# A change to a kernel

A Trainium2 kernel in Tile. Each change is traced through the code before it is run; then its result is given, and at the end why.

## The inputs

From the reference program:

~~~python
D_MODEL = 1024
BATCH = 1
SEQ = 512
DEPTH = 1
HEAD_DIM = 64
ROPE_THETA = 10000.0
NORM_EPS = 1e-6
NEG_INF = -1e30
DIFF_HEADS = 4
DIFF_V_DIM = 2 * HEAD_DIM
DIFF_WIDTH = DIFF_HEADS * DIFF_V_DIM
Q_BLOCK = 128
NSA_HEADS = 8
NSA_KV_GROUPS = 2
NSA_HEADS_PER_GROUP = NSA_HEADS // NSA_KV_GROUPS
NSA_WIDTH = NSA_HEADS * HEAD_DIM
KV_COLS = NSA_KV_GROUPS * HEAD_DIM
CMP_BLOCK = 32
CMP_STRIDE = 16
CMP_HIDDEN = 4 * HEAD_DIM
SLC_BLOCK = 64
SLC_TOPK = 16
WINDOW = 512
NSA_Q_BLOCK = 64
N_BRANCHES = 3
MIX_WIDTH = DIFF_WIDTH + NSA_WIDTH
IN_COLS = 2 * DIFF_HEADS * 2 * HEAD_DIM + DIFF_WIDTH + NSA_WIDTH + 6 * KV_COLS + NSA_HEADS * N_BRANCHES
D_FF = ((8 * D_MODEL + 3 * 256 - 1) // (3 * 256)) * 256
DEPTH_2 = 2
N_EVEN = (DEPTH_2 + 1) // 2
N_ODD = DEPTH_2 // 2
D_CONV_A = D_MODEL // 2
N_FOX_HEADS = (D_MODEL // 2) // HEAD_DIM
D_FOX = N_FOX_HEADS * HEAD_DIM
SHORT_CONV_WIDTH = 3
CONFORMER_CONV_WIDTH = 31
BLOCK_Q = 128
_FF_RAW = -(-8 * D_MODEL // 3)
OFF_GB = 0
def setup_inputs(seed=0):
    out = dict(first_inputs(seed))
    for name, value in second_inputs(seed + 1).items():
        if name != "x":
            out[name + "_2"] = value
    return out
def setup_inputs(seed=0):
    import zlib
    import numpy as np
    out = dict(_drawn_inputs(seed))
    spreads = {}
    factors = {'lambda_q2': 8.0,
     'k_cmp_pos': 8.0,
     'b_pw1_2': 5.798,
     'b_dw_2': 3.237,
     'ln_b_2': 6.635,
     'b_pw2_2': 3.814}
    for name, (base, spread) in spreads.items():
        noise = np.random.default_rng([zlib.crc32(name.encode()), seed]).standard_normal(out[name].shape)
        drawn = base * np.exp(spread * noise) if base else spread * noise
        out[name] = jnp.asarray(drawn.astype(out[name].dtype))
    for name, factor in factors.items():
        out[name] = (out[name] * factor).astype(out[name].dtype)
    return out
~~~

## The kernel

This version passes the check below. Parts that the changes do not touch are left out, as marked.

~~~python
from contextlib import ExitStack
from itertools import chain
import numpy as np
import concourse.bass as bass
import concourse.tile as tile
from concourse import mybir
from concourse._compat import with_exitstack
F32 = mybir.dt.float32
F32R = mybir.dt.float32r
BF16 = mybir.dt.bfloat16
AF = mybir.ActivationFunctionType
ALU = mybir.AluOpType
AX = mybir.AxisListType.X
MUL, ADD, SUB = ALU.mult, ALU.add, ALU.subtract
P = 128
S = 512
D = 1024
KC = D // P
DFF = 2816
NH = DFF // P
THIRDS = ((0, 8), (8, 8), (16, 6))
EPS = 1e-6
LN_EPS = 1e-5
NEG = -1e30
NC = 31
TAPS = 31
DQ, DK, DV, NQ, CK, CV, SK, SV, WK, WV, GT = (
    0, 512, 1024, 1536, 2048, 2176, 2304, 2432, 2560, 2688, 2816)
GB2, GC2, XA2, Q2, K2, V2, F2 = 0, 512, 1024, 1536, 2048, 2560, 3072
def _unit_list():
# ... lines 31 to 36 left out
    for l in range(3):
        u += [(n, l, j) for j in range(NH) for n in ("fg", "fu")]
        u += [("fd", l, t, m) for t in range(3) for m in range(KC)]
    u += [("in2", n, c) for n in ("q", "k", "gb", "gc", "xa") for c in range(4)]
    u += [("vf", i) for i in range(3)] + [("v2", i) for i in range(2)]
    u += [("wo2", k, m) for k in range(2) for m in range(4)]
    u += [("p1a", c) for c in range(8)] + [("p1g", c) for c in range(8)]
    u += [("p2", c) for c in range(8)]
    return {k: i for i, k in enumerate(u)}
UNITS = _unit_list()
COLS = {}
def _col(name, n):
    COLS[name] = (sum(w for _, w in COLS.values()), n)
# ... lines 50 to 52 left out
_col("b_pw1", 16)
_col("w_dw", 8 * TAPS)
_col("w_short", 12)
_col("subln", 1)
# ... lines 57 to 59 left out
NCOLS = sum(w for _, w in COLS.values())
CONST = {}
for _n, _w in (("causal", 128), ("tri", 128), ("bm", 4), ("rowok", 16), ("cmpmask", 512),
               ("cos", 512), ("sin", 512)):
    CONST[_n] = (sum(w for _, w in CONST.values()), _w)
NCONST = sum(w for _, w in CONST.values())
NPT1 = 1
L1_WANT = (0.5,) * 17 + (0.9,)
L2_WANT = (2.5,)
TURN = 1
KD = 15
NPE = (7,) * 5 + (16, 16, 12)
NPOOL = (11,) * 5 + (8, 8, 8)
NSUM = 6
NLATE = 5
CB = 9
NDIAG = max(NPE)
@with_exitstack
def kernel_body(ctx: ExitStack, tc: tile.TileContext, xT, cols_d, const_d, cw2_d, wts, outT):
    nc = tc.nc
    from concourse.masks import make_identity
    ctx.enter_context(tc.manual_schedule(engines={mybir.EngineType.PE}))
    constp = ctx.enter_context(tc.tile_pool(name="const", bufs=1))
    blkp = ctx.enter_context(tc.tile_pool(name="blk", bufs=12))
    rawp = ctx.enter_context(tc.tile_pool(name="raw", bufs=3))
    whp = ctx.enter_context(tc.tile_pool(name="wh", bufs=3))
    tmpp = ctx.enter_context(tc.tile_pool(name="tmp", bufs=7))
    smp = ctx.enter_context(tc.tile_pool(name="sm", bufs=8))
    statp = ctx.enter_context(tc.tile_pool(name="stat", bufs=2))
    accp = ctx.enter_context(tc.tile_pool(name="accp", bufs=1))
    dramp = ctx.enter_context(tc.tile_pool(name="dram", bufs=1, space=bass.MemoryType.DRAM))
    psum = ctx.enter_context(tc.tile_pool(name="psb", bufs=5, space=bass.MemoryType.PSUM))
    psum_s = ctx.enter_context(tc.tile_pool(name="pss", bufs=3, space=bass.MemoryType.PSUM))
    def blk(dt=F32):
        return blkp.tile([P, 4, S], dt, name="B", tag="B")
    def tmp(dt=F32):
        return tmpp.tile([P, S], dt, name="t", tag="t")
    def small(n=16):
        return smp.tile([P, n], F32, name="sm", tag="sm%d" % n)
    def bank(tag="b"):
        return psum.tile([P, S], F32, name=tag, tag="b")
    def sbank():
        return psum_s.tile([P, S], F32, name="s", tag="s")
    FULL = slice(0, S)
    HALF = (slice(0, S // 2), slice(S // 2, S))
    cols = constp.tile([P, NCOLS], F32, name="cols")
    gain0 = constp.tile([P, 8], F32, name="gain0")
    nc.sync.dma_start(out=gain0, in_=cols_d[:, 0:8])
    ident = constp.tile([P, P], F32, name="ident")
    make_identity(nc, ident)
    identb = constp.tile([P, P], BF16, name="identb")
    nc.gpsimd.tensor_copy(identb, ident)
    ones = constp.tile([P, P], F32, name="ones")
    nc.gpsimd.memset(ones, 1.0)
    mhalf = constp.tile([P, 4], F32, name="mhalf")
    nc.gpsimd.memset(mhalf, -0.5)
    maskn = constp.tile([P, P], BF16, name="maskn")
    maskp = constp.tile([P, P], BF16, name="maskp")
    tri = constp.tile([P, P], F32, name="tri")
    def col(name, i=0, n=1):
        o = COLS[name][0] + i
        return cols[:, o:o + n]
    wpools = [whp]
    wcount = [0]
    def wload(key, n=1024, lo=None, pool=None):
        raw = rawp.tile([P, 1024], F32, name="raw", tag="raw")
        nc.sync.dma_start(out=raw[:, :n], in_=wts[UNITS[key], :, :n])
        if pool is None:
            pool = wpools[wcount[0] % len(wpools)]
            wcount[0] += 1
        if pool is blkp:
            t = blk(F32R).rearrange("p c t -> p (c t)")
            hi, lw = t[:, 0:1024], t[:, 1024:2048]
        else:
            hi = pool.tile([P, 1024], F32R, name="whi", tag="whi")
            lw = pool.tile([P, 1024], F32R, name="wlo", tag="wlo")
        nc.scalar.activation(hi[:, :n], raw[:, :n], AF.Copy)
        (lo or nc.vector).tensor_tensor(lw[:, :n], raw[:, :n], hi[:, :n].bitcast(F32), op=SUB)
        return hi, lw
    def mm3(out, terms, start=True, stop=True):
        n = len(terms)
        for k, (ah, al, bh, bl) in enumerate(terms):
            nc.tensor.matmul(out, al, bh, start=start and k == 0, stop=False)
            nc.tensor.matmul(out, ah, bl, start=False, stop=False)
            nc.tensor.matmul(out, ah, bh, start=False, stop=stop and k == n - 1)
    class Act:
        def __init__(self, nch=8):
            self.h = [blk(F32R) for _ in range((nch + 3) // 4)]
            self.l = [blk(F32R) for _ in range((nch + 3) // 4)]
        def hi(self, c, ts=FULL):
            return self.h[c // 4][:, c % 4, ts]
        def lo(self, c, ts=FULL):
            return self.l[c // 4][:, c % 4, ts]
        def put(self, c, src, scale=None, ts=FULL):
            hi, lo = self.hi(c, ts), self.lo(c, ts)
            if scale is None:
                nc.scalar.activation(hi, src, AF.Copy)
                nc.vector.tensor_tensor(lo, src, hi.bitcast(F32), op=SUB)
            else:
                nc.scalar.activation(hi, src, AF.Copy, scale=scale)
                nc.vector.scalar_tensor_tensor(lo, src, scale, hi.bitcast(F32), op0=MUL, op1=SUB)
    def unit_mm(ps, w, act, k0, nk, woff=0, start=True, stop=True, ts=FULL):
        hi, lo = w
        mm3(ps, [(hi[:, woff + j * P:woff + (j + 1) * P], lo[:, woff + j * P:woff + (j + 1) * P],
                  act.hi(k0 + j, ts), act.lo(k0 + j, ts)) for j in range(nk)], start, stop)
    def unit_gen(ps, w, act, nk=KC, k0=0, woff=0, step=1, ts=FULL):
        for j in range(0, nk, step):
            n = min(step, nk - j)
            unit_mm(ps, w, act, k0 + j, n, woff + j * P, j == 0, j + n == nk, ts)
            yield 0.65 * n * (ts.stop - ts.start) / S
    def token_gen(ps, act, i, wv, step, n):
        for k in range(0, KC, 2):
            token_mm(ps, act, i, wv, step, n, (k, k + 1))
            yield 0.65 * n / 256
    def run(gen):
        for _ in gen:
            pass
    class Weave:
        def __init__(self, fill):
            self.fill = fill
            self.credit = 0.0
            self.over = False
        def want(self, t):
            self.credit += t
            while self.credit > 0 and not self.over:
                c = next(self.fill, None)
                if c is None:
                    self.over = True
                else:
                    self.credit -= c
        def until(self, cond):
            while not cond() and not self.over:
                c = next(self.fill, None)
                if c is None:
                    self.over = True
                else:
                    self.credit -= c
    class Start:
        def __init__(self, keys, pools):
            self.w = [wload(k, pool=p) for k, p in zip(keys, pools)]
            self.ps = None
        def step(self, act, k, ts):
            if self.ps is None:
                self.ps = [bank("mm") if n < 3 else sbank() for n in range(len(self.w))]
            for w, ps in zip(self.w, self.ps):
                o = slice(k * P, (k + 1) * P)
                mm3(ps[:, ts], [(w[0][:, o], w[1][:, o], act.hi(k, ts), act.lo(k, ts))], k == 0, k == KC - 1)
    class Stat:
        def __init__(self):
            self.acc = accp.tile([P, S], F32, name="acc", tag="acc")
            self.n = {}
            self.extra = [[], []]
        def add(self, src, ts=FULL, last=False):
            key = ts.start, ts.stop
            if last:
# ... lines 215 to 226 left out
            if ts == FULL:
                self.n["any"] = 1
    def colsum(srcs, tiles=range(4)):
        ps = sbank()
        for i in tiles:
            for k, s in enumerate(srcs):
                nc.tensor.matmul(ps[:, i:i + 1], s[:, i * P:(i + 1) * P], ones[:, 0:1],
                                 start=k == 0, stop=k == len(srcs) - 1)
        return ps
    def bcast(src, tiles=range(4)):
        ps = sbank()
        for i in tiles:
            nc.tensor.transpose(ps[:, i * P:(i + 1) * P], src[:, i:i + 1].to_broadcast([P, P]), ident)
        return ps
    class Rstd:
        def __init__(self, stat):
            self.stat = stat
            self.rc = statp.tile([P, 4], F32, name="rc", tag="rc")
            self.R = statp.tile([P, S], F32, name="R", tag="R")
        def one(self, h):
            t = slice(2 * h, 2 * h + 2)
            ps = colsum([self.stat.acc] + self.stat.extra[h], range(2 * h, 2 * h + 2))
            ms = small(4)
            nc.vector.tensor_scalar(ms[:, t], ps[:, t], 1.0 / D, EPS, op0=MUL, op1=ADD)
            nc.gpsimd.tensor_tensor(self.rc[:, t], ms[:, t], mhalf[:, t], op=ALU.pow)
        def two(self, h):
            pr = bcast(self.rc, range(2 * h, 2 * h + 2))
            nc.scalar.activation(self.R[:, HALF[h]], pr[:, HALF[h]], AF.Copy)
        def within(self, gen, n1, n2):
            n = 0
            for _ in gen:
                n += 1
                if n == n1:
                    self.one(0)
                    self.one(1)
                if n == n2:
                    self.two(0)
                    self.two(1)
# ... lines 265 to 270 left out
        def post(c, h):
            ts = HALF[h]
            x = xs[c // 4][:, c % 4, ts]
            t = tmp()
            nc.vector.scalar_tensor_tensor(t[:, ts], f[c // 4][:, c % 4, ts], col(gpost, c), rs.R[:, ts],
                                           op0=MUL, op1=MUL)
            (nc.gpsimd if c % 2 else nc.vector).tensor_tensor(x, x, t[:, ts], op=ADD)
            if gpre:
                act.put(c, x, scale=col(gpre, c), ts=ts)
                st.add(x, ts)
            else:
                nc.sync.dma_start(out=outT[c * P:(c + 1) * P, ts], in_=x)
        def go(c, h):
            if gpre:
                start.step(act, c, HALF[h])
# ... lines 286 to 314 left out
    def out_first(key, kh, act, f, lo=None):
        for mp in range(4):
            w = wload((key, kh, mp), lo=lo)
            for mi in range(2):
                m = mp * 2 + mi
                ps = bank("mm")
                yield from unit_gen(ps, w, act, 4, 0, mi * 512)
                nc.scalar.activation(f[m // 4][:, m % 4, :], ps, AF.Copy)
    def out_second(key, kh, act, f, xs, gpost, gpre, start_keys, start_pools, pre_keys, last=iter(())):
        fst = Stat()
        tail = []
# ... lines 326 to 334 left out
        def add(ps, m, ts):
            fm = f[m // 4][:, m % 4, ts]
            nc.vector.tensor_tensor(fm, ps[:, ts], fm, op=ADD)
            fst.add(fm, ts, last=m == 7)
# ... lines 339 to 343 left out
                def unit(ts, m=mp * 2 + mi, mi=mi, w=w):
                    ps = bank("mm")
                    yield from unit_gen(ps[:, ts], w, act, 4, 0, mi * 512, ts=ts)
                    add(ps, m, ts)
                tail.append(lambda h, unit=unit: unit(HALF[h]))
        return transition(tail, fst, f, xs, gpost, gpre, start_keys, start_pools, pre_keys)
    dscr = dramp.tile([8, 2, P, NDIAG * P], F32, name="dscr")
    def diag_jobs(pool):
        wsp = pool.tile([P, 2, 8 * TAPS], F32R, name="wsp")
# ... lines 353 to 366 left out
    def ffn(l, xs, start, act, st, gpost, gpre, start_keys, start_pools, pre_keys=None, extra=None):
        rs = Rstd(st)
        R = rs.R
        wys = ExitStack()
        wyp = wys.enter_context(tc.tile_pool(name="wy", bufs=1))
# ... lines 372 to 375 left out
        def pair(j):
            res = []
            for n in ("fg", "fu"):
                w = pre.pop((n, l, j), None) or wload((n, l, j))
                ps = bank("mm")
                yield from unit_gen(ps, w, act, step=2)
                res.append(ps)
            pairs[j] = res
# ... lines 384 to 410 left out
                def down(ts, m=m, w=w, hid=hid, nj=nj, t=t):
                    ps = bank("mm")
                    yield from unit_gen(ps[:, ts], w, hid, nj, ts=ts)
                    fm = f[m // 4][:, m % 4, ts]
                    if t == 0:
                        nc.scalar.activation(fm, ps[:, ts], AF.Copy)
                    else:
                        nc.vector.tensor_tensor(fm, ps[:, ts], fm, op=ADD)
                    if t == 2:
                        fst.add(fm, ts, last=m == 7)
# ... lines 421 to 427 left out
    class PT:
        def __init__(self, pool, i):
            self.h = pool.tile([P, 1408], F32R, name="pth%d" % i)
            self.l = pool.tile([P, 1408], F32R, name="ptl%d" % i)
            for t in (self.h, self.l):
                nc.gpsimd.memset(t[:, 0:P].bitcast(F32), 0.0)
        AV = ((0, 640, 512, 0), (1, 256, 384, 128), (2, 1152, 256, 256), (3, 0, 256, 256))
        def fill(self, p):
            def piece(parts, off):
                ps = bank("pt")
                for n, (i, kb) in enumerate(parts):
                    nc.tensor.transpose(ps[:, n * P:(n + 1) * P], p[i][:, kb * P:(kb + 1) * P], ident)
                n = len(parts) * P
                nc.scalar.activation(self.h[:, off:off + n], ps[:, :n], AF.Copy)
                nc.vector.tensor_tensor(self.l[:, off:off + n], ps[:, :n], self.h[:, off:off + n].bitcast(F32), op=SUB)
            piece([(i, 0) for i in range(4)], 640)
            piece([(3, 3), (1, 1), (2, 1), (3, 1)], P)
            piece([(2, 2), (3, 2)], 1152)
        def av(self, out, passes, start, stop):
            n = 0
            for kb, off, w, q0 in self.AV:
                for lhs, which in passes:
                    rhs = (self.h if which == "h" else self.l)[:, off:off + w]
                    nc.tensor.matmul(out[:, q0:], lhs(kb), rhs, start=start and n == 0,
                                     stop=stop and n == 4 * len(passes) - 1)
                    n += 1
    def scores(q, k1, k2, i, mask):
        n = (i + 1) * P
        w = max(256, n)
        ps = sbank()
        ql = q[:, i * P:(i + 1) * P]
        nc.tensor.matmul(ps[:, :w], ql, k1[:, :w], start=True, stop=False)
        nc.tensor.matmul(ps[:, :w], ql, k2[:, :w], start=False, stop=False)
        nc.tensor.matmul(ps[:, i * P:n], identb, mask, start=False, stop=True)
        return ps, n
    def rows(ppool):
        p = ppool.tile([P, 1280], F32, name="p", tag="p")
        return [p[:, o:o + n] for o, n in ((0, 128), (128, 256), (384, 384), (768, 512))]
    def softmax_rows(ppool, q, k1, k2):
        nm, sm = small(4), small(4)
        ps_ = rows(ppool)
        for i in range(4):
            s, n = scores(q, k1, k2, i, maskn)
            nc.vector.tensor_reduce(nm[:, i:i + 1], s[:, :n], axis=AX, op=ALU.max, negate=True)
            nc.scalar.activation(ps_[i], s[:, :n], AF.Exp, bias=nm[:, i:i + 1], accum_out=sm[:, i:i + 1])
        return ps_, sm
    def fold_halves(av, dst):
        t = tmp()
        nc.scalar.activation(t[0:64], av[64:128], AF.Copy)
        nc.vector.tensor_tensor(dst, av[0:64], t[0:64], op=ADD)
    def token_mm(ps, act, i, wv, step, n, ks=range(KC)):
        mm3(ps, [(act.hi(k)[:, i * P:(i + 1) * P], act.lo(k)[:, i * P:(i + 1) * P],
                  wv[k // step][0][:, (k % step) * n:(k % step) * n + n],
                  wv[k // step][1][:, (k % step) * n:(k % step) * n + n]) for k in ks],
            ks[0] == 0, ks[-1] == KC - 1)
    def pipeline(units, fil, want, hooks={}):
# ... lines 484 to 501 left out
        return tail
    def adv(gen, n=1):
        for _ in range(n):
            next(gen, None)
    with ExitStack() as es:
        l1 = es.enter_context(tc.tile_pool(name="l1", bufs=1))
        xs0 = [blk() for i in range(2)]
        cR = l1.tile([P, S], F32, name="cR")
        sR = l1.tile([P, S], F32, name="sR")
        con = blk().rearrange("p c t -> p (c t)")[:, 0:788]
        bm = l1.tile([P, 4], F32, name="bm")
        rowok = l1.tile([P, 16], F32, name="rowok")
        cmpb = l1.tile([P, S], BF16, name="cmpb")
        def xload(c):
            nc.sync.dma_start(out=xs0[c // 4][:, c % 4, :], in_=xT[c * P:(c + 1) * P, :])
# ... lines 517 to 539 left out
        rc, R = rs.rc, rs.R
        nc.vector.tensor_tensor(cR, cR, R, op=MUL)
        nc.vector.tensor_tensor(sR, sR, R, op=MUL)
        def cst(name):
            o, n = CONST[name]
            return con[:, o:o + n]
# ... lines 546 to 551 left out
        def proj(key, lo=None):
            w = wload(key, lo=lo)
            ps = bank("mm")
            unit_mm(ps, w, act, 0, KC)
            return ps
        def rope_gen(name, q, lo=None):
            ws = [wload(("in1", name + n), lo=lo) for n in "AB"]
            ps = []
            for w in ws:
                ps.append(bank("mm"))
                yield from unit_gen(ps[-1], w, act)
            scr[name] = rope_pair(name, q, ps)
        scr = {}
        def rope_pair(name, q, AB):
            A, B = AB
# ... lines 567 to 577 left out
            d = dramp.tile([4, P, S], F32, name="scr_" + name)
# ... lines 579 to 581 left out
        def load_rows(d, order):
            t = blk(F32R)
            for n, i in enumerate(order):
                nc.sync.dma_start(out=t[32 * n:32 * n + 32].bitcast(F32),
                                  in_=d[i].rearrange("(m r) t -> r m t", m=4))
            return t
        def load_q(d):
            return load_rows(d, (0, 1, 2, 3))
        def load_k(d):
            return load_rows(d, (0, 1, 2, 3)), load_rows(d, (2, 3, 0, 1))
        VC = [l1.tile([P, 4, P], F32R, name="vc%d" % g) for g in range(2)]
        PC = [[l1.tile([P, S], F32R, name="pc%d%d" % (g, i)) for i in range(2)] for g in range(2)]
        gates = l1.tile([P, 4, 24], F32, name="gates")
        nlam = l1.tile([P, 1], F32, name="nlam")
        sub8 = l1.tile([P, 1], F32, name="sub8")
        ptp = es.enter_context(tc.tile_pool(name="pt1", bufs=1))
        pp = es.enter_context(tc.tile_pool(name="p1", bufs=2))
        PTs = [PT(ptp, i) for i in range(NPT1)]
        npt = [0]
        def next_pt():
            npt[0] += 1
            return PTs[npt[0] % len(PTs)]
        KA, KB = load_k(rope_pair("ks", False, start.ps[0:2]))
        Q = [load_q(rope_pair("nq0", True, pq))]
        VV = blk(F32R)
# ... lines 607 to 617 left out
        nc.scalar.activation(z, z, AF.Exp, scale=-1.0)
# ... lines 619 to 621 left out
        cp = cpp.enter_context(tc.tile_pool(name="cmp", bufs=1))
# ... lines 623 to 643 left out
        cw2 = cp.tile([P, 2, 2, 64], F32, name="cw2")
# ... lines 645 to 659 left out
        def compress(s):
# ... lines 661 to 668 left out
            for w4 in range(4):
                raw = rawp.tile([P, 1024], F32, name="raw", tag="raw")
# ... lines 671 to 687 left out
            hT = cp.tile([P, 2, 62], F32, name="hT%d" % s)
# ... lines 689 to 709 left out
            else:
                for g in range(2):
                    rep = cp.tile([P, 2, P], F32, name="rep%d" % g)
# ... lines 713 to 719 left out
                    vt = cp.tile([P, P], F32R, name="vt%d" % g)
# ... lines 721 to 762 left out
        def dv_gen(c):
            if not dvt:
                dvt.extend((blk(F32R), blkx.tile([P, 4, S], F32R, name="dvl")))
            wv = [wload(("dv", c, i), lo=gp) for i in range(2)]
            for i in range(4):
                ps = bank("mm")
                yield from token_gen(ps[:, 0:256], act, i, wv, 4, 256)
                dh = dvt[0][:, i, c * 256:(c + 1) * 256]
                nc.scalar.activation(dh, ps[:, 0:256], AF.Copy, scale=rc[:, i:i + 1])
                nc.vector.scalar_tensor_tensor(dvt[1][:, i, c * 256:(c + 1) * 256], ps[:, 0:256], rc[:, i:i + 1],
                                               dh.bitcast(F32), op0=MUL, op1=SUB)
# ... lines 774 to 798 left out
        blkx = es.enter_context(tc.tile_pool(name="blkx", bufs=1))
# ... lines 800 to 805 left out
            def __init__(self, g, hh, src):
                self.g, self.hh, self.src = g, hh, src
# ... lines 808 to 823 left out
            def turn(self):
                self.pt = next_pt()
                self.pt.fill(self.p)
# ... lines 827 to 844 left out
        def load_d(i):
            qk[i] = (load_q(scr["dq%d" % i]),) + load_k(scr["dk%d" % i])
        class DiffUnit:
            def __init__(self, hd):
                self.hd = hd
# ... lines 850 to 870 left out
            def turn(self):
                self.pt = next_pt()
                self.pt.fill(self.p)
# ... lines 874 to 897 left out
        def out_gen():
            f1.extend(blk() for _ in range(2))
            yield from out_first("wo1", 1, mixn, f1, lo=gp)
# ... lines 901 to 904 left out
        def load_first():
            fills[0].want(100)
            load_d(0)
        last = pipeline(units, lambda k: fills[0 if k < KD else 1 if k < 17 else 2], L1_WANT,
                 {KD: load_first, 17: lambda: load_d(1)})
        for _ in range(2):
# ... lines 911 to 914 left out
    wxp = ctx.enter_context(tc.tile_pool(name="wx", bufs=3))
    starts = (wxp, wxp, wxp, whp)
    wpools.append(wxp)
    def reload_x(src):
        xs = [blk() for _ in range(2)]
        for i in range(2):
            nc.sync.dma_start(out=xs[i], in_=src[i * 512:(i + 1) * 512, :].rearrange("(c p) t -> p c t", p=P))
        return xs
    def ffn_keys(l):
        return [(n, l, j) for j in range(2) for n in ("fg", "fu")]
    def ffn_pre(l):
        return [((n, l, 2), 1024) for n in ("fg", "fu")]
    xs = reload_x(xT)
    start, act, st = out_second("wo1", 0, mixd, f, xs, "attn_post", "ffn_pre", ffn_keys(0), starts, ffn_pre(0), last)
    with tc.tile_pool(name="wsp", bufs=1) as wsp:
# ... lines 930 to 932 left out
    with ExitStack() as es:
        xd = dramp.tile([D, S], F32, name="xd")
        for i in range(2):
            nc.sync.dma_start(out=xd[i * 512:(i + 1) * 512, :].rearrange("(c p) t -> p c t", p=P), in_=xs[i])
        l2 = es.enter_context(tc.tile_pool(name="l2", bufs=1))
        ptp = es.enter_context(tc.tile_pool(name="pt2", bufs=1))
        pp = es.enter_context(tc.tile_pool(name="p2", bufs=2))
        rs = Rstd(st)
        rc, R = rs.rc, rs.R
        def proj2(key, lo=None):
            w = wload(key, lo=lo)
            ps = bank("mm")
            yield from unit_gen(ps, w, act)
            return ps
        fl = l2.tile([P, 4, 8], F32, name="fl")
        def v_gen(wv, n, step):
            V = blk(F32R)
# ... lines 950 to 962 left out
        def split2(c, ps, sc, dsts):
            t = tmp()
            nc.vector.tensor_tensor(t, ps, R, op=MUL)
            H, L = tmp(F32R), tmp(F32R)
            nc.scalar.activation(H, t, AF.Copy, scale=sc)
            nc.vector.scalar_tensor_tensor(L, t, sc, H.bitcast(F32), op0=MUL, op1=SUB)
            for a in range(2):
                r = slice(64 * a, 64 * a + 64)
                for dst, (u, v) in zip(dsts, ((H, L), (L, H))):
                    nc.sync.dma_start(out=dst[0:64, 2 * (c % 2) + a, :].bitcast(F32), in_=u[r].bitcast(F32))
                    nc.sync.dma_start(out=dst[64:128, 2 * (c % 2) + a, :].bitcast(F32), in_=v[r].bitcast(F32))
        QF, KF = [blk(F32R)], [(blk(F32R), blk(F32R))]
        vg = v_gen([pre.pop(("vf", i), None) or wload(("vf", i), n, pool=whp) for i, n in enumerate((792, 792, 528))],
                   264, 3)
        def pieces():
            for k, t in enumerate(vg):
                yield t
                if k == 7:
                    for c in range(2):
                        split2(c, start.ps[2 * c], -0.125, QF)
                        split2(c, start.ps[2 * c + 1], 1.0, KF[0])
# ... lines 984 to 988 left out
        nc.scalar.activation(az, az, AF.Exp, scale=-1.0)
        nc.scalar.activation(az, az, AF.Ln, bias=ones[:, 0:1])
        nc.vector.tensor_scalar(mz, fz, 0.0, None, op0=ALU.min)
        lf = l2.tile([P, 32], F32, name="lf")
# ... lines 993 to 997 left out
        def qk_more(c):
            if c == 2:
                QF.append(blk(F32R))
                KF.append((blk(F32R), blk(F32R)))
            ps = yield from proj2(("in2", "q", c), gp)
            split2(c, ps, -0.125, [QF[1]])
            ps = yield from proj2(("in2", "k", c), gp)
            split2(c, ps, 1.0, KF[1])
        mixa = []
        def conv_chunk(c):
            up = l2.tile([P, S + 2], F32, name="up")
# ... lines 1009 to 1027 left out
        def filler2():
            for c in (2, 3):
                yield from qk_more(c)
            wv = [wload(("v2", i), pool=whp, lo=gp) for i in range(2)]
            yield from v_gen(wv, 256, 4)
            for c in range(4):
                yield from conv_chunk(c)
        class FoxUnit:
            def __init__(self, h):
                self.h = h
# ... lines 1038 to 1057 left out
            def turn(self):
                self.pt = PTs[0]
                self.pt.fill(self.p)
# ... lines 1061 to 1075 left out
        def out2():
            f.extend(blk() for _ in range(2))
            yield from out_first("wo2", 0, mixa[0], f)
        fil = Weave(chain(filler2(), out2()))
        fil.want(7.8)
        pc = bank("mm")
        for i in range(4):
            for j in range(i + 1):
                nc.tensor.matmul(pc[:, 8 * i:8 * i + 8], tri if j == i else ones, lf[:, 8 * j:8 * j + 8],
                                 start=j == 0, stop=j == i)
        cc = l2.tile([P, 4, 8], F32, name="cc")
        ncc = l2.tile([P, 4, 8], F32, name="ncc")
        nc.vector.tensor_copy(cc, pc[:, 0:32].rearrange("p (i h) -> p i h", i=4))
        nc.vector.tensor_scalar(ncc, pc[:, 0:32].rearrange("p (i h) -> p i h", i=4), -1.0, None, op0=MUL)
        fil.want(2.6)
        pipeline([FoxUnit(h) for h in range(8)], lambda u: fil, L2_WANT, {4: lambda: fil.until(lambda: len(Vf) == 2)})
        fil.want(1000)
    xs = reload_x(xd)
# ... lines 1094 to 1097 left out
    with ExitStack() as es:
        l3 = es.enter_context(tc.tile_pool(name="l3", bufs=1))
        gtp = es.enter_context(tc.tile_pool(name="gt", bufs=3))
        ytp = es.enter_context(tc.tile_pool(name="yt", bufs=3))
        sqp = es.enter_context(tc.tile_pool(name="sq", bufs=2))
        rs = Rstd(st)
        R = rs.R
        cv = [blk() for _ in range(2)]
        PAD = TAPS - 1
        mu = l3.tile([P, S], F32, name="mu")
        rstd = l3.tile([P, S], F32, name="rstd")
        nshift = l3.tile([P, S], F32R, name="nshift")
        identr = l3.tile([P, P], F32R, name="identr")
        nc.scalar.activation(identr, ident, AF.Copy)
        s1 = l3.tile([P, S], F32, name="s1")
        s2 = rstd
        pairs = {c: start.ps[2 * c:2 * c + 2] for c in range(2)}
        def pair(c):
            res = []
            for n in ("p1a", "p1g"):
                w = pre.pop((n, c), None) or wload((n, c))
                ps = bank("mm")
                yield from unit_gen(ps, w, act, step=2)
                res.append(ps)
            pairs[c] = res
        gated = {}
        def gate(c):
            pa, pg = pairs.pop(c)
            up = ups[:, c % 3 * 544:c % 3 * 544 + PAD + S]
            u2 = blk(F32R).rearrange("p c t -> p (c t)")
            uh, ul = u2[:, 0:PAD + S], u2[:, 544:544 + PAD + S]
            nc.gpsimd.memset(up[:, 0:PAD], 0.0)
            zg, ta = [gtp.tile([P, S], F32, name="g", tag="g") for _ in range(2)]
            nc.vector.tensor_tensor(zg, pg, R, op=MUL)
            nc.scalar.activation(zg, zg, AF.Sigmoid, bias=col("b_pw1", 8 + c))
            nc.vector.tensor_tensor(ta, pa, R, op=MUL)
            yield
            nc.vector.scalar_tensor_tensor(up[:, PAD:], ta, col("b_pw1", c), zg, op0=ADD, op1=MUL)
            nc.scalar.activation(uh, up, AF.Copy)
            yield
            nc.vector.tensor_tensor(ul, up, uh.bitcast(F32), op=SUB)
            gated[c] = up, uh, ul
        def diag_load(c):
            res = []
            for q in range(0, NPE[c], 8):
                n = min(8, NPE[c] - q)
                pool = wpools[wcount[0] % len(wpools)] if c < 5 else whp
                wcount[0] += 1
                d2 = [pool.tile([P, 1024], F32R, name="d" + t, tag=t) for t in ("whi", "wlo")]
                for i in range(2):
                    nc.sync.dma_start(out=d2[i][:, :n * P].bitcast(F32), in_=dscr[c, i, :, q * P:(q + n) * P])
                res += [(k, d2[0][:, (k - q) * P:(k - q + 1) * P], d2[1][:, (k - q) * P:(k - q + 1) * P])
                        for k in range(q, q + n)]
            return res
        def pe_taps(c, pcv, diag, uh, ul, ts=FULL, part=slice(None)):
            last = diag[part][-1][0] == NPE[c] - 1
            t0, t1 = ts.start, ts.stop
            mm3(pcv[:, ts], [(dh, dl, uh[:, k + t0:k + t1], ul[:, k + t0:k + t1]) for k, dh, dl in diag[part]],
                diag[part][0][0] == 0, last and c < 2)
            if last and c >= 2:
                nc.tensor.matmul(pcv[:, ts], identr, nshift[:, ts], start=False, stop=True)
        def long_conv(c, pcv, up, ts=FULL):
            tap = lambda k: col("w_dw", c * TAPS + k)
            x = lambda k: up[:, k + ts.start:k + ts.stop]
            k1 = NPE[c]
            k0 = k1 + NPOOL[c]
            y2 = ytp.tile([P, S], F32, name="y", tag="y")[:, ts]
            nc.scalar.activation(y2, x(k1), AF.Identity, scale=tap(k1), bias=col("b_dw", c))
            for k in range(k1 + 1, k0):
                t = tmp()[:, ts]
                nc.scalar.activation(t, x(k), AF.Copy, scale=tap(k))
                nc.gpsimd.tensor_tensor(y2, y2, t, op=ADD)
            yield
            y = cv[c // 4][:, c % 4, ts]
            z = scr[:, c % 2, ts]
            late = c == 0 or c >= NLATE
            for n, k in enumerate(range(k0, TAPS)):
                o = y if n % 2 else z
                if n == 0 or n == 1 and late:
                    nc.vector.tensor_scalar(o, x(k), tap(k), None, op0=MUL)
                else:
                    nc.vector.scalar_tensor_tensor(o, x(k), tap(k), pcv[:, ts] if n == 1 else o, op0=MUL, op1=ADD)
                yield
            nc.vector.tensor_tensor(y, y, z, op=ADD)
            yield
            if late:
                nc.vector.tensor_tensor(y, y, pcv[:, ts], op=ADD)
                yield
            nc.vector.tensor_tensor(y, y, y2, op=ADD)
        def sums(c, d):
            if c == 0:
                nc.scalar.activation(s2, d, AF.Square)
                nc.gpsimd.tensor_copy(s1, d)
                return
            t = sqp.tile([P, S], F32, name="q", tag="q")
            nc.scalar.activation(t, d, AF.Square)
            if c < NSUM:
                nc.gpsimd.tensor_tensor(s1, s1, d, op=ADD)
                nc.gpsimd.tensor_tensor(s2, s2, t, op=ADD)
                if c == NSUM - 1:
                    pend.append((s1, s2))
            else:
                pend.append((d, t))
        pend = []
        scr = blk()
        ups = blk().rearrange("p c t -> p (c t)")
        rs.within(pair(2), 2, 4)
        es.enter_context(tc.manual_schedule(engines={mybir.EngineType.DVE}))
        for n in ("p1a", "p1g"):
            pre[n, 3] = wload((n, 3))
        run(gate(0))
        ds = [cv[c // 4][:, c % 4, :] for c in range(KC)]
        for c in range(KC - 1):
            nxt = gate(c + 1)
            up, uh, ul = gated[c]
            pcv = sbank()
            pe_taps(c, pcv, diag_load(c), uh, ul)
            conv = long_conv(c, pcv, up)
            adv(conv, 3)
            adv(nxt)
            adv(conv, 2)
            if c + 4 < KC:
                pre["p1a", c + 4] = wload(("p1a", c + 4))
            elif c == 5:
                start = Start([("p2", m) for m in range(2)], starts)
            elif c == 6:
                start.w.append(wload(("p2", 2), pool=wxp))
            adv(nxt)
            adv(conv, 2)
            if c + 4 < KC:
                pre["p1g", c + 4] = wload(("p1g", c + 4))
            elif c == 6:
                start.w.append(wload(("p2", 3), pool=whp))
            adv(nxt)
            if c == 1:
                pm = bank("mm")
                nc.tensor.matmul(pm, ones, ds[0], start=True, stop=True)
                nc.scalar.activation(nshift, pm, AF.Copy, scale=-1.0 / P)
            if c in (1, 2):
                nc.vector.tensor_tensor(ds[c - 1], ds[c - 1], nshift.bitcast(F32), op=ADD)
            if c:
                sums(c - 1, ds[c - 1])
            if c + 3 < KC:
                run(pair(c + 3))
            run(conv)
        c = KC - 1
        up, uh, ul = gated[c]
        pcv = sbank()
        diag = diag_load(c)
        sums(c - 1, ds[c - 1])
        first, late = pend[:1], pend[1:]
        psd = [bank("mm") for _ in range(2)]
        for h, ts in enumerate(HALF):
            nc.tensor.matmul(psd[h][:, ts], ones, first[0][0][:, ts], start=True, stop=False)
        early = small(8)
        pa = colsum([first[0][0]])
        nc.vector.tensor_scalar(early[:, 0:4], pa[:, 0:4], 1.0 / D, None, op0=MUL)
        pb = colsum([first[0][1]])
        nc.vector.tensor_scalar(early[:, 4:8], pb[:, 0:4], 1.0 / D, LN_EPS, op0=MUL, op1=ADD)
        q = sqp.tile([P, S], F32, name="q", tag="q")
        late.append((ds[c], q))
        m1, ms, rc = small(4), small(4), small(4)
        def square(h):
            nc.scalar.activation(q[:, HALF[h]], ds[KC - 1][:, HALF[h]], AF.Square)
        def stats(h):
            ts, t = HALF[h], slice(2 * h, 2 * h + 2)
            e = slice(4 + 2 * h, 6 + 2 * h)
            tiles = range(2 * h, 2 * h + 2)
            pa = colsum([d for d, _ in late], tiles)
            for k, (d, _) in enumerate(late):
                nc.tensor.matmul(psd[h][:, ts], ones, d[:, ts], start=False, stop=k == len(late) - 1)
            pb = colsum([t for _, t in late], tiles)
            nc.scalar.activation(mu[:, ts], psd[h][:, ts], AF.Copy, scale=1.0 / D)
            yield
            nc.vector.scalar_tensor_tensor(m1[:, t], pa[:, t], 1.0 / D, early[:, t], op0=MUL, op1=ADD)
            nc.vector.tensor_tensor(m1[:, t], m1[:, t], m1[:, t], op=MUL)
            nc.vector.tensor_tensor(m1[:, t], early[:, e], m1[:, t], op=SUB)
            nc.vector.scalar_tensor_tensor(ms[:, t], pb[:, t], 1.0 / D, m1[:, t], op0=MUL, op1=ADD)
            nc.gpsimd.tensor_tensor(rc[:, t], ms[:, t], mhalf[:, t], op=ALU.pow)
            yield
            pr = bcast(rc, tiles)
            nc.scalar.activation(rstd[:, ts], pr[:, ts], AF.Copy)
        pe_taps(c, pcv, diag, uh, ul, HALF[0])
        pe_taps(c, pcv, diag, uh, ul, HALF[1])
        run(long_conv(c, pcv, up, HALF[0]))
        square(0)
        nc.scalar.activation(ytp.tile([P, S], F32, name="y", tag="y")[:, 0:4], mhalf, AF.Silu)
        st0, st1 = stats(0), stats(1)
        conv = long_conv(c, pcv, up, HALF[1])
        adv(st0)
        adv(conv, CB)
        adv(st0)
        run(conv)
        run(st0)
        vact = Act()
        items = [(c, ts) for ts in HALF for c in range(KC)]
        n = len(items)
        def part(i):
            return ds[items[i][0]][:, items[i][1]]
        def centre(i):
            if i < n:
                nc.vector.tensor_tensor(part(i), part(i), mu[:, items[i][1]], op=SUB)
        def scale(i):
            if i < n:
                nc.vector.tensor_tensor(part(i), part(i), rstd[:, items[i][1]], op=MUL)
        def silu(i):
            if i < n:
                c = items[i][0]
                nc.scalar.activation(part(i), part(i), AF.Silu, scale=col("ln_g", c), bias=col("ln_b", c))
        with tc.manual_schedule(engines={mybir.EngineType.Activation}):
            for i in range(2):
                centre(i)
                scale(i)
            silu(0)
            square(1)
            for i, (c, ts) in enumerate(items):
                nc.scalar.activation(vact.hi(c, ts), part(i), AF.Copy)
                centre(i + 2)
                scale(i + 2)
                silu(i + 1)
                nc.vector.tensor_tensor(vact.lo(c, ts), part(i), vact.hi(c, ts).bitcast(F32), op=SUB)
                start.step(vact, c, ts)
                if i in (2, 4, 5):
                    adv(st1)
        f = [blk() for _ in range(2)]
        fst = Stat()
        tail = []
        for m in range(KC):
            w = None if m < 4 else wload(("p2", m), pool=whp if m > 4 else None)
            def pw2(ts, m=m, w=w):
                if m < 4:
                    ps = start.ps[m]
                else:
                    ps = bank("mm")
                    yield from unit_gen(ps[:, ts], w, vact, ts=ts)
                fm = f[m // 4][:, m % 4, ts]
                nc.scalar.activation(fm, ps[:, ts], AF.Identity, bias=col("b_pw2", m))
                fst.add(fm, ts, last=m == 7)
            if m < 5:
                run(pw2(FULL))
            else:
                tail.append(lambda h, pw2=pw2: pw2(HALF[h]))
    start, act, st = transition(tail, fst, f, xs, "mix_post1", "ffn_pre1", ffn_keys(2), starts, ffn_pre(2))
    ffn(2, xs, start, act, st, "ffn_post1", None, None, None)
def _chunk(W, k0, nk, cols):
    w = W[k0 * P:(k0 + nk) * P][:, cols]
    return w.reshape(nk, P, -1).transpose(1, 0, 2).reshape(P, -1)
def _pack_weights(a):
    out = np.zeros((len(UNITS), P, 1024), np.float32)
    def put(key, w):
        out[UNITS[key], :, :w.shape[1]] = w
    def halves(bases, which):
        return np.concatenate([np.arange(b + 32 * which, b + 32 * which + 32) for b in bases])
    W = a["w_in"][0]
# ... lines 1352 to 1362 left out
    c = np.concatenate([np.arange(SV, SV + 128), np.arange(WV, WV + 128), np.arange(GT, GT + 24)])
    for i, (k, n) in enumerate(((0, 3), (3, 3), (6, 2))):
        put(("vg", i), _chunk(W, k, n, c))
    for cc in range(2):
        for i in range(2):
            put(("dv", cc, i), _chunk(W, 4 * i, 4, np.arange(DV + 256 * cc, DV + 256 * cc + 256)))
    for s, n in enumerate(("k_cmp_w1", "v_cmp_w1")):
        w1 = a[n][0].reshape(16, P, 256)
        for i in range(4):
# ... lines 1372 to 1378 left out
    for l in range(2):
        w = a["w_ffn_in_2"][l]
        ffs.append((w[:, :DFF], w[:, DFF:], a["w_ffn_out_2"][l]))
    ar = lambda j: slice(j * P, (j + 1) * P)
    for l, (wg, wu, wd) in enumerate(ffs):
        for j in range(NH):
            put(("fg", l, j), _chunk(wg, 0, 8, ar(j)))
            put(("fu", l, j), _chunk(wu, 0, 8, ar(j)))
        for t, (j0, nj) in enumerate(THIRDS):
            for m in range(KC):
                put(("fd", l, t, m), _chunk(wd, j0, nj, ar(m)))
    W = a["w_in_2"][0]
    for n, b in (("q", Q2), ("k", K2), ("gb", GB2), ("gc", GC2), ("xa", XA2)):
        for c in range(4):
            put(("in2", n, c), _chunk(W, 0, 8, slice(b + c * P, b + (c + 1) * P)))
    c = np.concatenate([np.arange(V2, V2 + 256), np.arange(F2, F2 + 8)])
    for i, (k, n) in enumerate(((0, 3), (3, 3), (6, 2))):
        put(("vf", i), _chunk(W, k, n, c))
    for i in range(2):
        put(("v2", i), _chunk(W, 4 * i, 4, np.arange(V2 + 256, V2 + 512)))
    W = a["w_pw1_2"][0]
# ... lines 1400 to 1406 left out
    def put(name, w):
        o, n = COLS[name]
        out[:, o:o + n] = w
# ... lines 1410 to 1427 left out
def _constants():
    out = np.zeros((P, NCONST), np.float32)
    def put(name, w):
        o, n = CONST[name]
        out[:, o:o + n] = w
# ... lines 1433 to 1443 left out
    put("cos", np.tile(np.cos(ang), (4, 1)))
    put("sin", np.tile(np.sin(ang), (4, 1)))
    return out
def kernel(**inputs):
# ... lines 1448 to 1459 left out
    args = [nc.dram_tensor(n, v.shape, mybir.dt.from_np(v.dtype), kind="ExternalInput").ap() for n, v in arrays.items()]
    out = nc.dram_tensor("out_0_dram", (D, S), F32, kind="ExternalOutput").ap()
# ... lines 1462 to 1466 left out
~~~

## The check

Each version is built for the chip and then run in the instruction-level simulator with its race detector on. The run must end, and the outputs must be finite and agree with the reference within bounds. A version can fail by a data race, a semaphore race, a deadlock, NaN or inf, wrong values, a read of memory that it has not written, or a refusal by the build. The simulator fills memory that was never written with NaN and refuses most reads of bytes that still belong to an earlier tile. Tile gives a tile its slot at its first write; tiles of one tag take their slots in the order in which the code first writes them, while other ready work may be reordered; a deadlock over slots is found when the kernel is built.

## Change 1, to the kernel above

~~~diff
--- before.py
+++ after.py
@@ -68,11 +68,15 @@
 L2_WANT = (2.5,)
 TURN = 1
 KD = 15
-NPE = (7,) * 5 + (16, 16, 12)
+NPE = (7,) * 5 + (16, 16, 20)
 NPOOL = (11,) * 5 + (8, 8, 8)
 NSUM = 6
 NLATE = 5
-CB = 9
+LPE = (12, 20)
+LPOOL = (8, 6)
+LCUT = (8, 14)
+LPOS = (4, 2)
+LST = (4, 5, 6, 6)
 NDIAG = max(NPE)
 @with_exitstack
 def kernel_body(ctx: ExitStack, tc: tile.TileContext, xT, cols_d, const_d, cw2_d, wts, outT):
@@ -1149,18 +1153,17 @@
                 res += [(k, d2[0][:, (k - q) * P:(k - q + 1) * P], d2[1][:, (k - q) * P:(k - q + 1) * P])
                         for k in range(q, q + n)]
             return res
-        def pe_taps(c, pcv, diag, uh, ul, ts=FULL, part=slice(None)):
-            last = diag[part][-1][0] == NPE[c] - 1
+        def pe_taps(c, pcv, diag, uh, ul, ts=FULL, last=True):
             t0, t1 = ts.start, ts.stop
-            mm3(pcv[:, ts], [(dh, dl, uh[:, k + t0:k + t1], ul[:, k + t0:k + t1]) for k, dh, dl in diag[part]],
-                diag[part][0][0] == 0, last and c < 2)
+            mm3(pcv[:, ts], [(dh, dl, uh[:, k + t0:k + t1], ul[:, k + t0:k + t1]) for k, dh, dl in diag],
+                diag[0][0] == 0, last and c < 2)
             if last and c >= 2:
                 nc.tensor.matmul(pcv[:, ts], identr, nshift[:, ts], start=False, stop=True)
-        def long_conv(c, pcv, up, ts=FULL):
+        def long_conv(c, pcv, up, ts=FULL, k1=None, npool=None):
             tap = lambda k: col("w_dw", c * TAPS + k)
             x = lambda k: up[:, k + ts.start:k + ts.stop]
-            k1 = NPE[c]
-            k0 = k1 + NPOOL[c]
+            k1 = k1 or NPE[c]
+            k0 = k1 + (npool or NPOOL[c])
             y2 = ytp.tile([P, S], F32, name="y", tag="y")[:, ts]
             nc.scalar.activation(y2, x(k1), AF.Identity, scale=tap(k1), bias=col("b_dw", c))
             for k in range(k1 + 1, k0):
@@ -1245,50 +1248,53 @@
         pcv = sbank()
         diag = diag_load(c)
         sums(c - 1, ds[c - 1])
-        first, late = pend[:1], pend[1:]
-        psd = [bank("mm") for _ in range(2)]
-        for h, ts in enumerate(HALF):
-            nc.tensor.matmul(psd[h][:, ts], ones, first[0][0][:, ts], start=True, stop=False)
-        early = small(8)
-        pa = colsum([first[0][0]])
-        nc.vector.tensor_scalar(early[:, 0:4], pa[:, 0:4], 1.0 / D, None, op0=MUL)
-        pb = colsum([first[0][1]])
-        nc.vector.tensor_scalar(early[:, 4:8], pb[:, 0:4], 1.0 / D, LN_EPS, op0=MUL, op1=ADD)
+        pcv2 = bank("mm")
+        early, m1, m2, ms, rc = small(8), small(4), small(4), small(4), small(4)
         q = sqp.tile([P, S], F32, name="q", tag="q")
-        late.append((ds[c], q))
-        m1, ms, rc = small(4), small(4), small(4)
+        def early_sums():
+            pa = colsum([d for d, _ in pend])
+            nc.vector.tensor_scalar(early[:, 0:4], pa[:, 0:4], 1.0 / D, None, op0=MUL)
+            pb = colsum([t for _, t in pend])
+            nc.vector.tensor_scalar(early[:, 4:8], pb[:, 0:4], 1.0 / D, LN_EPS, op0=MUL, op1=ADD)
         def square(h):
             nc.scalar.activation(q[:, HALF[h]], ds[KC - 1][:, HALF[h]], AF.Square)
         def stats(h):
             ts, t = HALF[h], slice(2 * h, 2 * h + 2)
             e = slice(4 + 2 * h, 6 + 2 * h)
             tiles = range(2 * h, 2 * h + 2)
-            pa = colsum([d for d, _ in late], tiles)
-            for k, (d, _) in enumerate(late):
-                nc.tensor.matmul(psd[h][:, ts], ones, d[:, ts], start=False, stop=k == len(late) - 1)
-            pb = colsum([t for _, t in late], tiles)
-            nc.scalar.activation(mu[:, ts], psd[h][:, ts], AF.Copy, scale=1.0 / D)
+            pa = colsum([ds[KC - 1]], tiles)
+            pb = colsum([q], tiles)
             yield
             nc.vector.scalar_tensor_tensor(m1[:, t], pa[:, t], 1.0 / D, early[:, t], op0=MUL, op1=ADD)
-            nc.vector.tensor_tensor(m1[:, t], m1[:, t], m1[:, t], op=MUL)
-            nc.vector.tensor_tensor(m1[:, t], early[:, e], m1[:, t], op=SUB)
-            nc.vector.scalar_tensor_tensor(ms[:, t], pb[:, t], 1.0 / D, m1[:, t], op0=MUL, op1=ADD)
+            nc.vector.tensor_tensor(m2[:, t], m1[:, t], m1[:, t], op=MUL)
+            nc.vector.tensor_tensor(m2[:, t], early[:, e], m2[:, t], op=SUB)
+            nc.vector.scalar_tensor_tensor(ms[:, t], pb[:, t], 1.0 / D, m2[:, t], op0=MUL, op1=ADD)
             nc.gpsimd.tensor_tensor(rc[:, t], ms[:, t], mhalf[:, t], op=ALU.pow)
+            yield
+            pm = bcast(m1, tiles)
+            nc.scalar.activation(mu[:, ts], pm[:, ts], AF.Copy)
             yield
             pr = bcast(rc, tiles)
             nc.scalar.activation(rstd[:, ts], pr[:, ts], AF.Copy)
-        pe_taps(c, pcv, diag, uh, ul, HALF[0])
-        pe_taps(c, pcv, diag, uh, ul, HALF[1])
-        run(long_conv(c, pcv, up, HALF[0]))
+        pe_taps(c, pcv, diag[:LPE[0]], uh, ul, HALF[0])
+        diag = diag[:LPE[1]]
+        conv = long_conv(c, pcv, up, HALF[0], LPE[0], LPOOL[0])
+        adv(conv, LPOS[0])
+        early_sums()
+        run(conv)
+        pe_taps(c, pcv2, diag[:LCUT[0]], uh, ul, HALF[1], False)
         square(0)
         nc.scalar.activation(ytp.tile([P, S], F32, name="y", tag="y")[:, 0:4], mhalf, AF.Silu)
         st0, st1 = stats(0), stats(1)
-        conv = long_conv(c, pcv, up, HALF[1])
+        conv = long_conv(c, pcv2, up, HALF[1], LPE[1], LPOOL[1])
         adv(st0)
-        adv(conv, CB)
+        pe_taps(c, pcv2, diag[LCUT[0]:LCUT[1]], uh, ul, HALF[1], False)
+        nb = TAPS - LPE[1] - LPOOL[1] + 2
+        adv(conv, nb)
         adv(st0)
-        run(conv)
+        adv(st0)
         run(st0)
+        pe_taps(c, pcv2, diag[LCUT[1]:], uh, ul, HALF[1])
         vact = Act()
         items = [(c, ts) for ts in HALF for c in range(KC)]
         n = len(items)
@@ -1309,7 +1315,6 @@
                 centre(i)
                 scale(i)
             silu(0)
-            square(1)
             for i, (c, ts) in enumerate(items):
                 nc.scalar.activation(vact.hi(c, ts), part(i), AF.Copy)
                 centre(i + 2)
@@ -1317,8 +1322,10 @@
                 silu(i + 1)
                 nc.vector.tensor_tensor(vact.lo(c, ts), part(i), vact.hi(c, ts).bitcast(F32), op=SUB)
                 start.step(vact, c, ts)
-                if i in (2, 4, 5):
-                    adv(st1)
+                if i == LPOS[1]:
+                    run(conv)
+                    square(1)
+                adv(st1, LST.count(i))
         f = [blk() for _ in range(2)]
         fst = Stat()
         tail = []
~~~

### Trace

1. The hunks, in the diff's order.
   - Constants: `NPE[7]` goes 12 to 20, so `NDIAG` goes 16 to 20 and `dscr` widens. `CB` goes; `LPE`, `LPOOL`, `LCUT`, `LPOS` and `LST` arrive.
   - `pe_taps`: `part` is replaced by a sliced `diag` and a `last` flag. `long_conv` gains `k1` and `npool`.
   - The last chunk: `psd` (two "b" banks) goes and `pcv2` (one "b" bank) comes. `early_sums` is new, `m2` (tag sm4) is new, and `mu` now comes from `bcast(m1)`. HALF[1] taps run in three cuts into `pcv2`.
   - The normalisation loop: `square(1)` and the end of `conv` move to `i == LPOS[1]`. `adv(st1)` moves from i in (2, 4, 5) to `LST.count(i)`.

2. Diagonal tiles in `whp` (3 slots). `diag_load(7)` runs q = 0, 8, 16 with n = 8, 8, 4, so it makes three tiles where 12 taps made two. The `("p2", 3)` weights also sit in `whp` and live through the `start.step` calls. Can the third diagonal tile get a slot? Tile 0 (taps 0 to 7) is last read by `pe_taps(c, pcv2, diag[:LCUT[0]], ...)`. Tile 2 (taps 16 to 19) is first read by `diag[LCUT[1]:]`, later in the fixed PE order. The slot of tile 0 is free by then, so no cycle exists.

3. `wcount` now advances by 3 instead of 2 in `diag_load(7)`, so the parity for `("p2", 4)` flips between `whp` and `wxp`. Either pool frees its slots after the `start.step` calls, which come earlier on PE. Parts 5 to 7 still go to `whp`. The rotation inside `transition` and `ffn` is partly left out; the printed lines show no hold that waits on itself.

4. `diag_jobs` is partly left out, so how it fills taps 12 to 19 of `dscr[7]` cannot be read. The shape `[8, 2, P, NDIAG * P]` has room for 20 taps, and `diag_load` reads up to column 20 * P = 2560, the edge exactly.

5. Accumulation flags. HALF[0]: `diag[:12]` into `pcv`, start at tap 0, then `identr`/`nshift` closes it, since `last` defaults to True and c = 7. HALF[1]: `diag[:8]` starts (tap 0) without stop; `diag[8:14]` has `diag[0][0] == 8`, so no start; `diag[14:20]` has none either, and `nshift` closes. The group has its bank to itself, so no other start clears its bits, which the Trainium skill (PSUM) says would happen over the whole bank and quadrants.

6. Tap coverage. HALF[0]: PE 0 to 11, ACT with Pool 12 to 19, DVE 20 to 30. HALF[1]: PE 0 to 19, ACT with Pool 20 to 25, DVE 26 to 30. All 31 taps are covered once in both. `nb` = 31 - 20 - 6 + 2 = 7: one yield after the Pool taps, five DVE taps, one after `y + z`. The generator then stands before the add of `pcv2`; `late` is true for c = 7. The rest runs at i = 2, after the final `pe_taps` in code order. That closes.

7. PSUM slots. Tag "b" (5): `pcv2` plus three of `start.ps`, fewer than before. Tag "s" (3): `pcv`, then early `pa` and `pb`, then the pairs of `stats`. `pcv` is free after `run(conv)` of HALF[0]. Later `start.ps[3]` holds one, and st1 has `pa` and `pb` in the other two; DVE reads both before `pm` needs a slot. No deadlock appears.

8. Statistics. `pend` is [(s1, s2), (ds[6], t6)], where `s2` is `rstd` itself. `early_sums` reads `s2` before `rstd[:, ts]` is written in the last part of `stats(0)`. `m1` keeps the mean and the square goes to `m2`, so `bcast(m1, tiles)` gives the mean of each token along the columns. The sums are the same eight chunks as before. `sqp` has 2 slots for t6 and q. Fine.

9. The sections of `stats` are now four: colsums; DVE ops and the power; `pm` with `mu[:, ts]`; `pr` with `rstd[:, ts]`. For st0: one `adv`, then two, then `run`. All four finish before the loop, so `mu[:, 0:256]` and `rstd[:, 0:256]` are set for items 0 to 7.

10. For st1: does each section come before its reader? `LST = (4, 5, 6, 6)`: one step at the end of i = 4 (colsums), one at the end of i = 5 (DVE), two at the end of i = 6 (`mu[:, 256:512]`, then `rstd[:, 256:512]`). The call `adv(st1, LST.count(i))` is the last line of the body.

11. The readers: `items = [(c, ts) for ts in HALF for c in range(KC)]`, so item 8 is (0, HALF[1]). The body calls `centre(i + 2)` and `scale(i + 2)` after the `vact.hi` line. Trips by hand: i = 0 takes item 2; i = 5 takes item 7, still HALF[0]; i = 6 takes item 8. So at i = 6 `nc.vector.tensor_tensor(part(8), part(8), mu[:, 256:512], op=SUB)` is emitted before the `mu[:, 256:512]` copy at the end of the same trip. In the earlier code the three steps ended at i = 5, one trip before this reader.

12. Could something else have filled `mu[:, 256:512]`? `mu` is an `l3` tile of bufs 1, and the only printed write is `nc.scalar.activation(mu[:, ts], ...)` in `stats`; st0 wrote columns 0 to 255 only. Dependencies follow code order, and DVE is under `manual_schedule`, so the read is not moved behind the write; the write becomes a later write that waits on the read. The bytes are either never written or left by tiles of the closed pools of earlier layers.

13. The same trip has `scale(8)` reading `rstd[:, 256:512]`, which still holds the sums of squares in `s2`. Those bytes were written, so this alone would be a wrong factor, met after the `mu` read. Items 9 to 15 are emitted from i = 7 on and see the right values.

14. Weighing: taps, banks, slots and statistics close. The read of `mu[:, 256:512]` at i = 6 precedes its only writer on every schedule. The forecast is that the simulator stops at this read of bytes that `mu` never received; NaN carried onward is the lesser alternative if the fill is not refused at once.

Verdict before the run: it reads memory that it has not written, or goes out of bounds (chance of passing: 3 in 100).

### Result

The version read memory that it had not written, or went out of bounds.

~~~text
RuntimeError: Attempt to read data for sbuf tensor mu_11651 (id: 1405) accessed memory that's potentially conflicting with
  - whi_11119 (line 138, id: 1342)
~~~

## Trying a fix

Step 11 found this fault: `mu_11651` (id 1405) is the `mu` tile read by `centre(8)` at i = 6, and `whi_11119` (id 1342, line 138) is the earlier tile whose bytes still lie under its unwritten columns. Pulling `LST` one trip forward also cures step 13's `rstd` read.

~~~diff
--- before.py
+++ after.py
@@ -77,5 +77,5 @@
 LCUT = (8, 14)
 LPOS = (4, 2)
-LST = (4, 5, 6, 6)
+LST = (3, 4, 5, 5)
 NDIAG = max(NPE)
 @with_exitstack
~~~

All four sections of `st1` now end at i = 5, so `mu` and `rstd` are written before `centre(8)` and `scale(8)` at i = 6. The column sums at i = 3 still follow `run(conv)` and `square(1)` at i = 2. No tile is added and the "s" banks rotate in the same order. The remaining risk is a hidden fault in the left-out `diag_jobs` or later weight rotation; that looks small. Chance of passing: 90 in 100.

The patched version passed the check.

The run confirms that the four sections, issued by the end of trip 5, cure the fault; the patched version was not run on a chip. The new order of `stats(1)` is what `centre(8)` and `scale(8)` need. It gives up one trip of slack: the column sums now follow `run(conv)` and `square(1)` by one trip instead of two. The cure of the `rstd` read was not tested alone.

## Why change 1 failed

The checker refuses most reads of bytes that still belong to an earlier tile, this one included. The dependencies that Tile builds follow the code's order, so no wait puts a read behind a write that the code issues later. Before the change, `if i in (2, 4, 5)` ended `stats(1)` one trip ahead of that read.

A chip (not run) would be harmed: by the code's order, chunk 0 of the second half would have stale bytes subtracted and be scaled by `rstd` columns that still hold sums of squares.

The trace in hindsight. The forecast was right, and steps 10 and 11 decided it. Step 12 left open "either never written or left by tiles of the closed pools"; the message settles it for an earlier `whi` tile. Step 13's second fault did not show in the first run, which stopped at `mu`; in the patched version the `rstd` copy is also issued by the end of i = 5. Step 4 rested on the left-out `diag_jobs`, and step 3 partly on `transition` and `ffn`; the patched version passed with both left as they were.

To carry over. When a generator that fills a tile is rescheduled inside a loop that prefetches ahead, such as `centre(i + 2)`, compare the trip in which the section that writes the columns is issued with the trip in which the prefetch first reads those columns, including the order inside that trip.
